# A change to a kernel

A Trainium2 kernel in Tile. Each change is traced through the code before it is run; then its result is given, and at the end why.

## The inputs

From the reference program:

~~~python
D_MODEL = 1024
BATCH = 1
SEQ = 256
DEPTH = 2
HEAD_DIM = 64
Q_BLOCK = 128
ROPE_THETA = 10000.0
EPS = 1e-6
NSA_HEADS = 8
NSA_KV_GROUPS = 2
NSA_CMP_LEN = 32
NSA_CMP_STRIDE = 16
NSA_CMP_HIDDEN = 128
NSA_SEL_LEN = 64
NSA_SEL_TOPK = 16
NSA_WINDOW = 512
FORCE_SCORE = 1e9
NSA_WIDTH = NSA_HEADS * HEAD_DIM
NSA_KV_WIDTH = NSA_KV_GROUPS * HEAD_DIM
FOX_HEADS = 8
FOX_WIDTH = FOX_HEADS * HEAD_DIM
MEM_LEN = 256
MEM_HEADS = 4
MEM_HEAD_DIM = 128
MEM_WIDTH = MEM_HEADS * MEM_HEAD_DIM
N_BRANCH = 3
IN_SPLITS = (NSA_WIDTH, 6 * NSA_KV_WIDTH, 3 * NSA_HEADS, NSA_WIDTH,
             3 * FOX_WIDTH, FOX_HEADS, FOX_WIDTH,
             MEM_WIDTH, MEM_WIDTH,
             N_BRANCH * D_MODEL)
IN_WIDTH = sum(IN_SPLITS)
kernel_name = 'hybrid_nsa_fox_memory_block'
_drawn_inputs = setup_inputs
def setup_inputs(seed: int = 0) -> dict:
    key = jax.random.key(seed)
    ks = jax.random.split(key, 24)
    f32 = jnp.float32
    L = DEPTH
    def nrm(k, shape, scale):
        return jax.random.normal(k, shape, f32) * scale
    def gain(k, shape):
        return 1.0 + 0.05 * jax.random.normal(k, shape, f32)
    cmp_in = NSA_CMP_LEN * HEAD_DIM
    return {
        'x': nrm(ks[0], (BATCH, SEQ, D_MODEL), 1.0),
        'mem': nrm(ks[1], (BATCH, MEM_LEN, D_MODEL), 1.0),
        'norm_g': gain(ks[2], (L, D_MODEL)),
        'mem_norm_g': gain(ks[3], (L, D_MODEL)),
        'w_in': nrm(ks[4], (L, D_MODEL, IN_WIDTH), D_MODEL ** -0.5),
        'nsa_q_norm': gain(ks[5], (L, HEAD_DIM)),
        'nsa_k_norm': gain(ks[6], (L, 3, HEAD_DIM)),
        'cmp_pe_k': nrm(ks[7], (L, NSA_CMP_LEN, HEAD_DIM), 0.1),
        'cmp_w1_k': nrm(ks[8], (L, cmp_in, NSA_CMP_HIDDEN), cmp_in ** -0.5),
        'cmp_w2_k': nrm(ks[9], (L, NSA_CMP_HIDDEN, HEAD_DIM), NSA_CMP_HIDDEN ** -0.5),
        'cmp_pe_v': nrm(ks[10], (L, NSA_CMP_LEN, HEAD_DIM), 0.1),
        'cmp_w1_v': nrm(ks[11], (L, cmp_in, NSA_CMP_HIDDEN), cmp_in ** -0.5),
        'cmp_w2_v': nrm(ks[12], (L, NSA_CMP_HIDDEN, HEAD_DIM), NSA_CMP_HIDDEN ** -0.5),
        'fox_q_norm': gain(ks[13], (L, HEAD_DIM)),
        'fox_k_norm': gain(ks[14], (L, HEAD_DIM)),
        'fox_f_bias': jax.random.uniform(ks[15], (L, FOX_HEADS), f32, 1.0, 4.0),
        'mem_q_norm': gain(ks[16], (L, MEM_HEAD_DIM)),
        'mem_k_norm': gain(ks[17], (L, MEM_HEAD_DIM)),
        'w_mem_kv': nrm(ks[18], (L, D_MODEL, 2 * MEM_WIDTH), D_MODEL ** -0.5),
        'w_branch_a': nrm(ks[19], (L, NSA_WIDTH, D_MODEL), NSA_WIDTH ** -0.5),
        'w_branch_b': nrm(ks[20], (L, FOX_WIDTH, D_MODEL), FOX_WIDTH ** -0.5),
        'w_branch_m': nrm(ks[21], (L, MEM_WIDTH, D_MODEL), MEM_WIDTH ** -0.5),
        'w_out': nrm(ks[22], (L, D_MODEL, D_MODEL), D_MODEL ** -0.5),
    }
def setup_inputs(seed=0):
    import zlib
    import numpy as np
    out = dict(_drawn_inputs(seed))
    spreads = {}
    factors = {'norm_g': 3.022,
     'mem_norm_g': 8.0,
     'nsa_q_norm': 8.0,
     'nsa_k_norm': 8.0,
     'cmp_pe_k': 8.0,
     'cmp_pe_v': 4.378,
     'fox_q_norm': 8.0,
     'fox_k_norm': 8.0,
     'mem_q_norm': 8.0,
     'mem_k_norm': 8.0}
    for name, (base, spread) in spreads.items():
        noise = np.random.default_rng([zlib.crc32(name.encode()), seed]).standard_normal(out[name].shape)
        drawn = base * np.exp(spread * noise) if base else spread * noise
        out[name] = __import__('jax').numpy.asarray(drawn.astype(out[name].dtype))
    for name, factor in factors.items():
        out[name] = (out[name] * factor).astype(out[name].dtype)
    return out
~~~

## The kernel

This version passes the check below. Parts that the changes do not touch are left out, as marked.

~~~python
from contextlib import ExitStack
import numpy as np
import concourse.bass as bass
import concourse.tile as tile
from concourse import mybir
from concourse._compat import with_exitstack
F32 = mybir.dt.float32
F32R = mybir.dt.float32r
BF16 = mybir.dt.bfloat16
AF = mybir.ActivationFunctionType
ALU = mybir.AluOpType
AXX = mybir.AxisListType.X
D = 1024
T = 256
NT = 2
NEG = -1e30
EPS = 1e-6
C_Q, C_K1, C_K2, C_SA = 0, 512, 1024, 1304
C_FQ, C_FK, C_FV, C_F, C_SB = 1816, 2328, 2840, 3352, 3360
C_MQ, C_SM, C_MG = 3872, 4384, 4896
def shape_constants():
# ... lines 22 to 27 left out
    ident = np.eye(128, dtype=np.float32)
    p = np.arange(128)
    ntri = -(p[:, None] <= p[None, :]).astype(np.float32)
    even = (p[:, None] == 2 * np.arange(64)[None, :]).astype(np.float32)
    odd = (p[:, None] == 2 * np.arange(64)[None, :] + 1).astype(np.float32)
    t = np.arange(T).reshape(NT, 128).T
# ... lines 34 to 41 stand in the diff
    cm = np.where(p[None, :] <= p[:, None], 0.0, NEG).astype(np.float32)
    cstb = np.concatenate([ident, cm], 1).astype(ml_dtypes.bfloat16)
# ... lines 44 to 49 stand in the diff
    sb = ctx.enter_context(tc.tile_pool(name="sb", bufs=1))
    ps = ctx.enter_context(tc.tile_pool(name="ps", bufs=1, space=bass.MemoryType.PSUM))
    def S(shape, tag, bufs=1, dt=F32):
        return sb.tile(shape, dt, tag=tag, name=tag, bufs=bufs)
    def bank(tag, bufs):
# ... lines 55 to 61 stand in the diff
    def stream():
        def mkv(l):
            return split_rows(I["w_mem_kv"][l], 0, 512) + split_rows(I["w_mem_kv"][l], 512, 512)
        out = mkv(0)
        for l in range(2):
# ... lines 67 to 83 stand in the diff
                out += mkv(1)
# ... lines 85 to 96 stand in the diff
            v, n = raw.rearrange("p (k f) -> p k f", k=2), sum(c.shape[1] for c in spec)
        c0 = 0
        for c in spec:
            nc.sync.dma_start(v[:, :, c0:c0 + c.shape[1]], c.rearrange("(k p) f -> p k f", p=128))
            c0 += c.shape[1]
        loaded.append((v, n))
    def split_w():
        if len(parts) == len(W):
            return
        v, n = loaded[len(parts)]
# ... lines 107 to 112 stand in the diff
    used = [0]
    def next_w():
        q = used[0]
        used[0] += 1
        while len(parts) < min(q + 1 + LEAD, len(W)):
            while len(loaded) < min(len(parts) + RAW, len(W)) and len(loaded) <= len(parts):
                load_w()
            split_w()
        return parts[q]
    clock = [0]
    conts, units, pipe = [], [], [None, None]
    def later(d, fn):
        conts.append((clock[0] + d, fn))
    def tick():
        clock[0] += 1
        t_, p_ = pipe
        pipe[1], pipe[0] = t_, None
        if t_:
            t_.transpose()
        if p_:
            p_.product()
        if units:
            u_ = units.pop(0)
            u_.scores()
            pipe[0] = u_
        due = [c for c in conts if c[0] <= clock[0]]
        conts[:] = [c for c in conts if c[0] > clock[0]]
        for _, fn in due:
            fn()
    done_ = set()
    def mark(k):
        done_.add(k)
    def need(k):
        for _ in range(60):
# ... lines 147 to 150 left out
    def gemm_steps(act, pp, g, last, consume):
        hi, lo = act[:2]
        wh, wl, n = next_w()
        for t in range(NT):
            ts = slice(t * 128, (t + 1) * 128)
            o_ = pp[t][:, :n]
            for k in range(2):
                kg = g * 2 + k
# ... lines 159 to 164 left out
    def gemm(act, kk, consume, between=None):
        pp = [pmm(), pmm()]
        for g in range(kk // 2):
            gemm_steps(act, pp, g, g == kk // 2 - 1, consume)
            if between:
                between(g)
    cst = S([128, cst_d.shape[1]], "cst")
# ... lines 172 to 181 stand in the diff
    load_w()
    load_w()
    off = [0]
    def take(n):
        off[0] += n
        return cst[:, off[0] - n:off[0]]
    ident = take(128)
    cos = take(128).rearrange("p (t d) -> p t d", t=2)
    sin = take(128).rearrange("p (t d) -> p t d", t=2)
# ... lines 191 to 201 stand in the diff
        evq[0] += 1
        if evq[0] % 2:
            nc.scalar.activation(dst, src, AF.Copy)
        else:
            nc.vector.tensor_copy(dst, src)
    def b3(ap, nh, w):
        return ap[:, :, None].to_broadcast([ap.shape[0], nh, w])
    def heads(p, n):
        return p.rearrange("p (h d) -> p h d", h=n)
    def rstd_of(ss, width, tag, scale=1.0):
# ... lines 212 to 218 left out
    def ss_heads(src, nh, w, scale=1.0):
        sq = T2()[:, :nh * w]
        ss = S([128, 8], "ss", bufs=6)[:, :nh]
        nc.scalar.activation(sq, src, AF.Square, scale=scale)
        nc.vector.tensor_reduce(ss, heads(sq, nh), axis=AXX, op=ALU.add)
# ... lines 224 to 235 stand in the diff
        for k in range(4):
            nc.tensor.transpose(q[:, k * 128:(k + 1) * 128], src[:, k * 128:(k + 1) * 128], ident)
        ts = slice(t * 128, (t + 1) * 128)
        split_evac(hi[:, k0:k0 + 4, ts], lo[:, k0:k0 + 4, ts], q.rearrange("p (k t) -> p k t", k=4), scale)
    def rope(dst, src, nh, Ct, St):
        tmp = heads(T2()[:, :nh * 64], nh)
        nc.vector.tensor_tensor(dst, src, Ct, op=ALU.mult)
        nc.vector.tensor_tensor(tmp[:, :, 0:32], src[:, :, 32:64], St[:, :, 0:32], op=ALU.mult)
        nc.vector.tensor_tensor(tmp[:, :, 32:64], src[:, :, 0:32], St[:, :, 32:64], op=ALU.mult)
        nc.gpsimd.tensor_tensor(dst, dst, tmp, op=ALU.add)
# ... lines 246 to 253 stand in the diff
        mT = act_pair(8, "aT")
        rm = []
        for t in range(NT):
# ... lines 257 to 263 stand in the diff
                    later(1 + 2 * t + k0 // 4, f)
                else:
                    f()
# ... lines 267 to 277 left out
        if spread:
            later(5, stats)
        else:
# ... lines 281 to 289 stand in the diff
            def s1():
                kn = T2()[:, :512]
                nc.vector.tensor_tensor(heads(kn, 4), heads(p, 4), b3(r, 4, 128), op=ALU.mult)
                def s2():
# ... lines 294 to 304 stand in the diff
    class Out:
        def __init__(self, per_o, dv, done):
            self.per_o, self.dv, self.done, self.left = per_o, dv, done, per_o
            self.O = None
# ... lines 309 to 312 left out
    class Unit:
        def __init__(self, nk, qs, ks, vs, out, o0, causal):
            self.nk, self.qs, self.ks, self.vs, self.out, self.o0, self.causal = nk, qs, ks, vs, out, o0, causal
            self.nh = 512 // nk
        def scores(self):
            nh, nk = self.nh, self.nk
            sp = pS().rearrange("p (h k) -> p h k", h=nh)
# ... lines 320 to 328 left out
            for h in range(nh):
                nc.scalar.activation(self.P[:, h * nk:(h + 1) * nk], sp[:, h, :], AF.Exp, bias=m[:, h:h + 1])
        def transpose(self):
# ... lines 332 to 338 stand in the diff
            for h in range(self.nh):
                for kb in range(nkb):
                    b = h * nkb + kb
                    nc.tensor.matmul(O[:, self.o0 + h, :], self.PT[:, b * 128:(b + 1) * 128], self.vs[h](kb),
                                     start=(kb == 0), stop=(kb == nkb - 1))
            self.out.left -= self.nh
            if self.out.left == 0:
                self.out.done(O)
    def attn_units(t, qT, kT, V, nheads, dv, causal, done):
        nk = T if (t == 1 or not causal) else 128
        nh = 512 // nk
        per_o = 4 if dv == 64 else 2
        res = []
        for o0 in range(0, nheads, per_o):
            out = Out(per_o, dv, lambda O, o0=o0: done(o0, per_o, O))
            for h0 in range(o0, o0 + per_o, nh):
                hs = range(h0, h0 + nh)
# ... lines 356 to 361 stand in the diff
    for t in range(NT):
        nc.sync.dma_start(x[t], I["x"][0, t * 128:(t + 1) * 128, :])
    nc.sync.dma_start(cst[:, 128:], cst_d[:, 128:])
    nc.sync.dma_start(cstb, cstb_d)
    for l in range(2):
        sm = S([128, 264], "smallp")
        g4 = sm[:, 0:256].rearrange("p (a d) -> p a d", a=4)
        nc.sync.dma_start(sm[:, 0:64], bcast(I["nsa_q_norm"], 128, l * 64, 64))
# ... lines 370 to 377 stand in the diff
        nc.sync.dma_start(gcol[0:64, 0:1], col("fox_q_norm"))
        nc.sync.dma_start(gcol[0:64, 1:2], col("fox_k_norm"))
        nc.sync.dma_start(gcol[:, 2:3], col("mem_q_norm"))
# ... lines 381 to 383 left out
        for i, nm in enumerate(("k", "v")):
# ... lines 385 to 387 left out
        mg = S([128, 1], "mg")
# ... lines 389 to 403 left out
        hT = act_pair(8, "aT")
        def norm_x():
            for t in range(NT):
                xn = S([128, D], "t4", bufs=2)
                ss = S([128, 1], "ssx", bufs=4)
# ... lines 409 to 416 stand in the diff
        later(1, norm_x)
        need("mem")
# ... lines 419 to 432 stand in the diff
            def s1():
                nc.vector.tensor_tensor(kr, kr, b3(r, 2, 64), op=ALU.mult)
# ... lines 435 to 455 stand in the diff
                for t in range(NT):
                    for a in range(2):
# ... lines 458 to 460 left out
            for g in range(2):
                src = q[:, g * 128:(g + 1) * 128].rearrange("p (n c) -> p c n", c=8)
# ... lines 463 to 474 left out
        def forget():
# ... lines 476 to 494 left out
            def s2():
                cp = pT()
                nc.tensor.matmul(cp[:, 0:8], ntri, lf[:, 0, :], start=True, stop=True)
                nc.tensor.matmul(cp[:, 8:16], ntri, lf[:, 1, :], start=True, stop=False)
                nc.tensor.matmul(cp[:, 8:16], nones, lf[:, 0, :], start=False, stop=True)
# ... lines 500 to 506 stand in the diff
            rope(qr, heads(p, 8), 8, tb(Ct[:, t, 0, :], 8), tb(St[:, t, 0, :], 8))
            def s1():
                qp = T2()[:, :512].rearrange("p (j g d) -> p j g d", j=4, g=2)
                for g in range(2):
                    nc.vector.tensor_tensor(qp[:, :, g, :], qr[:, g * 4:g * 4 + 4, :], b3(r[:, g * 4:g * 4 + 4], 4, 64),
                                            op=ALU.mult)
                def s2():
# ... lines 514 to 527 stand in the diff
            def s1():
                q = pT()
                nc.tensor.transpose(q[:, 0:60], ch, ident[0:60, 0:60])
                hs = S([128, 30], "cmphs", bufs=2)
                nc.vector.tensor_reduce(hs, q[:, 0:60].rearrange("p (a n) -> p n a", a=2), axis=AXX, op=ALU.add)
                th = S([128, 30], "cmpth", bufs=2)
# ... lines 534 to 546 left out
            def key(sT):
                kp = pT()
                nc.tensor.matmul(kp[0:30, 0:64], sT, w2[:, 0, :], start=True, stop=True)
                kk = S([30, 64], "ckk")
# ... lines 551 to 555 left out
                def s4():
                    kn = S([30, 2, 64], "ckn")
                    for g in range(2):
                        nc.vector.scalar_tensor_tensor(kn[:, g, :], kk, r, g4[0:30, 1, :], op0=ALU.mult, op1=ALU.mult)
# ... lines 560 to 583 stand in the diff
                cc = half * 8 + c
                nc.tensor.matmul(hp[0:60, 0:128], Lhl[i][:, cc, 0:60], wh[:, c, :], start=(cc == 0), stop=False,
                                 skip_group_check=True)
                nc.tensor.matmul(hp[0:30, 0:128], Lhl[i][:, cc, 0:30], wl[:, c, :], start=False, stop=(cc == 15),
# ... lines 588 to 603 stand in the diff
                nc.vector.tensor_reduce(m, sm_, axis=AXX, op=ALU.max)
                nc.vector.tensor_scalar(m, m, -1e29, None, op0=ALU.max)
                nc.vector.tensor_tensor(sm_, sm_, b3(m, 8, 15), op=ALU.subtract)
                self.e = S([128, 8, 16], "ce")
                nc.gpsimd.memset(self.e, 0.0)
                nc.scalar.activation(self.e[:, :, 0:15], sm_, AF.Exp)
# ... lines 610 to 616 stand in the diff
                    nc.vector.tensor_tensor(e, e, b3(d, 8, 16), op=ALU.mult)
                norm()
            def transpose(self):
                q = pT()
                nc.tensor.transpose(q[:, 0:128], self.e.rearrange("p h n -> p (h n)"), ident)
# ... lines 622 to 644 stand in the diff
        def on_fqk(dst, is_q):
            def f(t, p):
# ... lines 647 to 665 left out
                    later(2 + t, lambda: s2(4))
                later(1, s1)
# ... lines 668 to 689 stand in the diff
                need(("o" + key, l, t))
                nc.gpsimd.tensor_tensor(os_[t], os_[t], sg[:, t, :], op=ALU.mult)
                def g():
                    to_T(res, os_[t], t, 0)
                    mark(("oT" + key, l, t))
                later(1, g)
            for t in range(NT):
                f(t)
            return res
        def simple(qT, kT_, V_, nheads, dv, causal, key):
            os_ = [S([128, 512], "o", bufs=2) for t in range(NT)]
            for t in range(NT):
                def done(h0, nh, O, t=t):
                    rd = S([128, 4], "rd", bufs=4)[:, :nh]
                    nc.vector.reciprocal(rd, O[:, :, dv])
                    nc.vector.tensor_tensor(heads(os_[t], nheads)[:, h0:h0 + nh, :], O[:, :, 0:dv], b3(rd, nh, dv),
                                            op=ALU.mult)
                    if h0 + nh == nheads:
                        mark(("o" + key, l, t))
                units.extend(attn_units(t, qT, kT_, V_, nheads, dv, causal, done))
            return os_
        def merge_gate():
            th = [S([128, NT, 512], "t4", bufs=2) for n in range(2)]
# ... lines 713 to 717 left out
        def branch(i, act, th, key):
            need(("oT" + key, l, 0))
            need(("oT" + key, l, 1))
            for n in range(2):
                def f(t, p, n=n):
                    uv, tn = u[:, t, n * 512:(n + 1) * 512], th[n][:, t]
                    if i == 0:
                        nc.vector.scalar_tensor_tensor(uv, tn, 1.0, p, op0=ALU.add, op1=ALU.mult)
                    else:
                        nc.vector.scalar_tensor_tensor(tn, tn, 1.0, p, op0=ALU.add, op1=ALU.mult)
                        nc.gpsimd.tensor_tensor(uv, uv, tn, op=ALU.add)
# ... lines 729 to 739 stand in the diff
                z = T2()[:, :512]
                nc.vector.tensor_tensor(heads(z, 4), heads(p, 4), b3(r, 4, 128), op=ALU.mult)
                def s2():
# ... lines 743 to 761 stand in the diff
        uT = act_pair(8, "aT")
        branch(2, om_, th, "m")
        pp = [[pmm() for t in range(NT)] for n in range(2)]
        def on_out(n):
            def f(t, p):
                ns = slice(n * 512, (n + 1) * 512)
                nc.vector.tensor_tensor(x[t][:, ns], p, x[t][:, ns], op=ALU.add)
                if l == 1:
                    nc.sync.dma_start(out_d[0, t * 128:(t + 1) * 128, ns], x[t][:, ns])
            return f
        for n, g in ((0, 0), (0, 1), (1, 0), (1, 1), (0, 2), (0, 3), (1, 2), (1, 3)):
            gemm_steps(uT, pp[n], g, g == 3, on_out(n))
            if l == 0 and (n, g) == (1, 1):
                mrow, gbm = mem_load()
# ... lines 776 to 800 left out
~~~

## The check

Each version is built for the chip and then run in the instruction-level simulator with its race detector on. The run must end, and the outputs must be finite and agree with the reference within bounds. A version can fail by a data race, a semaphore race, a deadlock, NaN or inf, wrong values, a read of memory that it has not written, or a refusal by the build. The simulator fills memory that was never written with NaN and refuses most reads of bytes that still belong to an earlier tile. Tile gives a tile its slot at its first write; tiles of one tag take their slots in the order in which the code first writes them, while other ready work may be reordered; a deadlock over slots is found when the kernel is built. The race detector takes semaphore waits and drains, with what follows from them, as order. Queue order serves between TensorE's matmuls and transposes, except in the row-tile case below; on another engine it does not order a compute instruction's write after an earlier compute instruction's read, whatever the distance. It also counts as data races, when nothing orders them, two engines on one PSUM bank and 32-partition quadrant, reads included; two matmuls from different row tiles of one tiling mode into one bank and quadrant; and two Pool instructions in which different Q7 cores both read or both write the same 16 partitions, the cores being counted from each operand's start partition. A wait on an engine's compute instruction covers its earlier compute instructions. Most reads of SBUF or PSUM bytes last written under another tensor's name are refused, padding included.

## Change 1, to the kernel above

~~~diff
--- before.py
+++ after.py
@@ -34,8 +34,8 @@
     n = np.arange(15)
     cmask = np.where(16 * n[None, None, :] + 31 <= t[:, :, None], 0.0, NEG).astype(np.float32)
     rows = np.arange(128)
-    r, g = rows // 32, (rows // 16) % 2
-    bmask = 0.5 * ((g * 4 + r)[:, None] == np.arange(8)[None, :]).astype(np.float32)
+    g = (rows // 16) % 2
+    bmask = 0.5 * (g[:, None] == np.arange(2)[None, :]).astype(np.float32)
     parts = [ident, cos2, sin2, ntri, even, odd, cmask, bmask]
     cst = np.concatenate([a.reshape(128, -1) for a in parts], 1).astype(np.float32)
     import ml_dtypes
@@ -44,6 +44,7 @@
     return np.ascontiguousarray(cst), np.ascontiguousarray(cstb)
 def bcast(ap, parts, offset, n):
     return bass.AP(tensor=ap.tensor, offset=ap.offset + offset, ap=[[0, parts], [1, n]])
+ZB = True
 @with_exitstack
 def hybrid_kernel(ctx: ExitStack, tc, I, cst_d, cstb_d, out_d):
     nc = tc.nc
@@ -55,7 +56,7 @@
         return lambda: ps.tile([128, 512], F32, tag=tag, name=tag, bufs=bufs)
     pmm, pS, pT, pO = bank("mm", 4), bank("S", 1), bank("T", 2), bank("O", 1)
     def T2():
-        return S([128, 520], "t2", bufs=6)
+        return S([128, 520], "t2", bufs=5)
     def split_rows(w, c0, n):
         k = w.shape[0]
         return [[w[r:r + 256, c0:c0 + n]] for r in range(0, k, 256)]
@@ -67,17 +68,21 @@
             w = I["w_in"][l]
             out += split_rows(w, C_K1, 512)
             out += [a + b for a, b in zip(split_rows(w, C_K2, 280), split_rows(w, C_F, 8))]
-            out += split_rows(w, C_Q, 512)
+            out += split_rows(w, C_Q, 512) + [a + ["grd"] for a in split_rows(w, C_SA, 512)]
             cw = [[I[f"cmp_w1_{nm}"][l][r:r + 1024, :]] for nm in ("k", "v") for r in (0, 1024)]
             for a, b in zip(split_rows(w, C_FK, 512), cw):
                 out += [a, b]
-            for c in ( C_FQ, C_FV, C_SA, C_MQ, C_SB, C_SM, C_MG, C_MG + 512):
+            for c in (C_FQ, C_FV, C_MQ, C_SB, C_SM, C_MG, C_MG + 512):
                 out += split_rows(w, c, 512)
             for i, nm in enumerate("abm"):
                 if i:
                     out += split_rows(w, C_MG + i * D, 512) + split_rows(w, C_MG + i * D + 512, 512)
                 for n in (0, 512):
-                    out += split_rows(I[f"w_branch_{nm}"][l], n, 512)
+                    wb = I[f"w_branch_{nm}"][l]
+                    if i == 0:
+                        out += [[wb[g * 256 + r:g * 256 + r + 128, n:n + 512] for g in range(2)] for r in (0, 128)]
+                    else:
+                        out += split_rows(wb, n, 512)
             o0, o1 = split_rows(I["w_out"][l], 0, 512), split_rows(I["w_out"][l], 512, 512)
             out += o0[:2] + o1[:2] + o0[2:] + o1[2:]
             if l == 0:
@@ -85,12 +90,18 @@
         return out
     W = stream()
     loaded, parts = [], []
-    RAW, LEAD, WB = 4, 1, 2
+    RAW, LEAD, WB = 3, 1, 2
     def load_w():
         if len(loaded) == len(W):
             return
-        spec = W[len(loaded)]
+        spec = [c for c in W[len(loaded)] if c != "grd"]
         raw = S([128, 1024], "wraw", bufs=RAW)
+        if spec[0].shape[0] == 128:
+            v, n = raw.rearrange("p (k f) -> p k f", k=2), 512
+            for g, c in enumerate(spec):
+                nc.sync.dma_start(v[g * 64:(g + 1) * 64], c.rearrange("(k d) f -> d k f", d=64))
+            loaded.append((v, n))
+            return
         if spec[0].shape[0] == 1024:
             v, n = raw.rearrange("p (k f) -> p k f", k=8), 128
         else:
@@ -107,6 +118,14 @@
         k = v.shape[1]
         wh = S([128, 1024], "whi", bufs=WB, dt=F32R).rearrange("p (k f) -> p k f", k=k)
         wl = S([128, 1024], "wlo", bufs=WB, dt=F32R).rearrange("p (k f) -> p k f", k=k)
+        if "grd" in W[len(parts)]:
+            for j in range(2):
+                src = v[:, j].rearrange("p (g r d) -> p g r d", g=2, r=4)
+                h_, l_ = [w_[:, j].rearrange("p (r g d) -> p g r d", g=2, r=4) for w_ in (wh, wl)]
+                nc.scalar.activation(h_, src, AF.Copy)
+                nc.vector.tensor_tensor(l_, src, h_.bitcast(F32), op=ALU.subtract)
+            parts.append((wh, wl, n))
+            return
         nc.scalar.activation(wh[:, :, :n], v[:, :, :n], AF.Copy)
         nc.vector.tensor_tensor(wl[:, :, :n], v[:, :, :n], wh[:, :, :n].bitcast(F32), op=ALU.subtract)
         parts.append((wh, wl, n))
@@ -172,10 +191,15 @@
     cstb = S([128, 256], "cstb", dt=BF16)
     identb, cmb = cstb[:, 0:128], cstb[:, 128:256]
     mrow0 = S([128, NT, D], "big")
-    gb0 = S([128, D], "gb")
-    for c in (0, 512):
+    def gain_rows(ap, offset):
+        h = [S([128, 512], tag, bufs=2) for tag in ("PTh", "PTl")]
+        for i in range(2):
+            nc.sync.dma_start(h[i], bcast(ap, 128, offset + i * 512, 512))
+        return h
+    gb0 = [S([128, 512], tag, bufs=2) for tag in ("PTh", "PTl")]
+    for i, c in enumerate((0, 512)):
         nc.sync.dma_start(mrow0[:, 0, c:c + 512], I["mem"][0, 0:128, c:c + 512])
-        nc.sync.dma_start(gb0[:, c:c + 512], bcast(I["mem_norm_g"], 128, c, 512))
+        nc.sync.dma_start(gb0[i], bcast(I["mem_norm_g"], 128, c, 512))
         if c == 0:
             nc.scalar.dma_start(cst[:, 0:128], cst_d[:, 0:128])
     nc.sync.dma_start(mrow0[:, 1], I["mem"][0, 128:256, :])
@@ -191,11 +215,10 @@
     ntri = take(128)
     sel = [take(64), take(64)]
     cmask = take(30).rearrange("p (t n) -> p t n", t=2)
-    bmask = take(8)
+    bmask = take(2)
     mhalf = S([128, 16], "mhalf")
     nc.gpsimd.memset(mhalf, -0.5)
-    nones = S([128, 128], "nones")
-    nc.gpsimd.memset(nones, -1.0)
+    nones = ntri[:, 127:128].to_broadcast([128, 128])
     x = [S([128, D], f"x{t}") for t in range(NT)]
     evq = [0]
     def evac(dst, src):
@@ -224,12 +247,12 @@
         return ss
     def split_evac(hi, lo, src, scale=1.0):
         nc.scalar.activation(hi, src, AF.Copy, scale=scale)
-        if scale == 1.0:
+        if isinstance(scale, float) and scale == 1.0:
             nc.vector.tensor_tensor(lo, src, hi.bitcast(F32), op=ALU.subtract)
         else:
             nc.vector.scalar_tensor_tensor(lo, src, scale, hi.bitcast(F32), op0=ALU.mult, op1=ALU.subtract)
     def act_pair(kk, tag):
-        return (S([128, kk, T], tag + "h", bufs=2, dt=F32R), S([128, kk, T], tag + "l", bufs=2, dt=F32R))
+        return [S([128, kk * T], tag + hl, bufs=2, dt=F32R).rearrange("p (k t) -> p k t", k=kk) for hl in "hl"]
     def to_T(dst, src, t, k0, scale=1.0):
         hi, lo = dst[:2]
         q = pT()
@@ -246,8 +269,8 @@
     def tb(ap, nh):
         return ap[:, None, :].to_broadcast([128, nh, 64])
     def mem_load():
-        mrow, gb = S([128, NT, D], "big"), S([128, D], "gb")
-        nc.sync.dma_start(gb, bcast(I["mem_norm_g"], 128, D, D))
+        mrow = S([128, NT, D], "big")
+        gb = gain_rows(I["mem_norm_g"], D)
         nc.sync.dma_start(mrow, I["mem"][0].rearrange("(t p) d -> p t d", p=128))
         return mrow, gb
     def mem_norm(mrow, gb, spread):
@@ -257,7 +280,7 @@
             xn = S([128, D], "t4", bufs=2)
             for k0 in (0, 4):
                 ks = slice(k0 * 128, k0 * 128 + 512)
-                nc.vector.tensor_tensor(xn[:, ks], mrow[:, t, ks], gb[:, ks], op=ALU.mult)
+                nc.vector.tensor_tensor(xn[:, ks], mrow[:, t, ks], gb[k0 // 4], op=ALU.mult)
                 def f(xn=xn, t=t, k0=k0):
                     to_T(mT, xn[:, k0 * 128:k0 * 128 + 512], t, k0)
                 if spread:
@@ -281,9 +304,8 @@
             stats()
         return mT, rm
     def mem_kv(l, mT, rm):
-        KT = S([128, 4, T], "mKT")
-        V = S([128, NT, 4, 129], "mV")
-        nc.gpsimd.memset(V[:, :, :, 128:129], 2.0)
+        KT = [S([128, 4, T], f"mK{i}", dt=F32R) for i in range(2)]
+        V = [S([128, NT, 512], f"mV{i}", dt=F32R) for i in range(2)]
         def on_k(t, p):
             ss = ss_heads(p, 4, 128, scale=rm[t])
             r = rstd_of(ss, 128, "rmk", rm[t])
@@ -294,11 +316,13 @@
                     q = pT()
                     for h in range(4):
                         nc.tensor.transpose(q[:, h * 128:(h + 1) * 128], kn[:, h * 128:(h + 1) * 128], ident)
-                    evac(KT[:, :, t * 128:(t + 1) * 128], q.rearrange("p (h t) -> p h t", h=4))
+                    ts = slice(t * 128, (t + 1) * 128)
+                    split_evac(KT[0][:, :, ts], KT[1][:, :, ts], q.rearrange("p (h t) -> p h t", h=4))
                 later(1 + t, s2)
             later(1, s1)
         def on_v(t, p):
-            nc.scalar.activation(V[:, t, :, 0:128], heads(p, 4), AF.Copy, scale=rm[t])
+            nc.scalar.activation(V[0][:, t], p, AF.Copy, scale=rm[t])
+            nc.vector.scalar_tensor_tensor(V[1][:, t], p, rm[t], V[0][:, t].bitcast(F32), op0=ALU.mult, op1=ALU.subtract)
         gemm(mT, 8, on_k)
         gemm(mT, 8, on_v)
         return KT, V
@@ -332,7 +356,7 @@
             q = pT()
             for b in range(4):
                 nc.tensor.transpose(q[:, b * 128:(b + 1) * 128], self.P[:, b * 128:(b + 1) * 128], ident)
-            self.PT = S([128, 512], "PT", bufs=2)
+            self.PT = S([128, 512], "PTh", bufs=2)
             evac(self.PT, q)
         def product(self):
             O, nkb = self.out.tile(), self.nk // 128
@@ -356,6 +380,62 @@
                 res.append(Unit(nk, [lambda h=h: qT(h, t) for h in hs], [lambda h=h: kT(h, nk) for h in hs],
                                 [lambda kb, h=h: V(h, kb) for h in hs], out, h0 - o0, causal))
         return res
+    class OutT:
+        def __init__(self, n, done):
+            self.left, self.done, self.O = n, done, None
+        def add(self, cols, lhsT, rhs):
+            first = self.O is None
+            if first:
+                self.O = pO()
+            nc.tensor.matmul(self.O[:, cols], lhsT, rhs, start=first, stop=False, skip_group_check=True)
+        def close(self):
+            self.left -= 1
+            if self.left == 0:
+                self.done(self.O)
+    class UnitT:
+        def __init__(self, groups, score, gate, value, out, cols):
+            self.groups, self.score, self.gate, self.value, self.out, self.cols = groups, score, gate, value, out, cols
+        def scores(self):
+            n = self.groups
+            w = 512 // n
+            bank_ = pS()
+            self.score(bank_)
+            sp = bank_.rearrange("p (h k) -> p h k", h=n)
+            m = S([128, 4], "m", bufs=4)[:, :n]
+            nc.vector.tensor_reduce(m, sp, axis=AXX, op=ALU.max, negate=True)
+            self.P = S([128, 512], "P", bufs=2)
+            d = S([128, 4], "d", bufs=4)[:, :n]
+            for h in range(n):
+                nc.scalar.activation(self.P[:, h * w:(h + 1) * w], sp[:, h, :], AF.Exp, bias=m[:, h:h + 1],
+                                     accum_out=d[:, h:h + 1])
+            nc.vector.reciprocal(d, d)
+            if self.gate is not None:
+                g = self.gate()
+                dg = d if len(g.shape) == 2 else heads(d, g.shape[1])
+                nc.vector.tensor_tensor(dg, dg, g, op=ALU.mult)
+            P3 = heads(self.P, n)
+            nc.gpsimd.tensor_tensor(P3, P3, b3(d, n, w), op=ALU.mult)
+        def transpose(self):
+            q = pT()
+            for b in range(2):
+                for j in range(2):
+                    o_ = (b * 2 + j) * 128
+                    i_ = (j * 2 + b) * 128
+                    nc.tensor.transpose(q[:, o_:o_ + 128], self.P[:, i_:i_ + 128], ident)
+            self.PT = [S([128, 512], tag, bufs=2, dt=F32R) for tag in ("PTh", "PTl")]
+            split_evac(self.PT[0], self.PT[1], q)
+        def product(self):
+            for b in range(2):
+                vh, vl = self.value(b)
+                ph, pl = [x_[:, b * 256:(b + 1) * 256] for x_ in self.PT]
+                self.out.add(self.cols, vh, ph)
+                self.out.add(self.cols, vh, pl)
+                self.out.add(self.cols, vl, ph)
+            self.out.close()
+    Vp = [S([128, 2, NT, 192], f"Vp{i}", dt=F32R) for i in range(2)]
+    kcT = [S([128, 2, 16], f"kcT{i}", dt=F32R) for i in range(2)]
+    for z_ in Vp + kcT:
+        nc.gpsimd.memset(z_.bitcast(F32) if ZB else z_, 0.0)
     mT, rm = mem_norm(mrow0, gb0, False)
     load_w()
     load_w()
@@ -370,8 +450,7 @@
         nc.sync.dma_start(sm[:, 64:256], bcast(I["nsa_k_norm"], 128, l * 192, 192))
         fbias = sm[:, 256:264]
         nc.sync.dma_start(fbias, bcast(I["fox_f_bias"], 128, l * 8, 8))
-        gb = S([128, D], "gb")
-        nc.sync.dma_start(gb, bcast(I["norm_g"], 128, l * D, D))
+        gb = gain_rows(I["norm_g"], l * D)
         gcol = S([128, 4], "gcol")
         nc.gpsimd.memset(gcol, 1.0)
         col = lambda name: I[name][l:l + 1, :].rearrange("a p -> p a")
@@ -409,8 +488,10 @@
                 nc.scalar.activation(xn, x[t], AF.Square, accum_out=ss)
                 r = rstd_of(ss, D, "rx")
                 def f(t=t, xn=xn, r=r):
-                    nc.vector.scalar_tensor_tensor(xn, x[t], r, gb, op0=ALU.mult, op1=ALU.mult)
                     for k0 in (0, 4):
+                        ks = slice(k0 * 128, k0 * 128 + 512)
+                        nc.vector.scalar_tensor_tensor(xn[:, ks], x[t][:, ks], r, gb[k0 // 4],
+                                                       op0=ALU.mult, op1=ALU.mult)
                         later(1 + k0 // 4 + t, lambda k0=k0: to_T(hT, xn[:, k0 * 128:k0 * 128 + 512], t, k0))
                 later(1 + t, f)
             later(5, lambda: mark(("h", l)))
@@ -419,14 +500,12 @@
         mKT, mV = mem_kv(l, mT, rm)
         done_.discard("mem")
         need(("h", l))
-        ksT, kwT = S([128, T], "ksT"), S([128, T], "kwT")
-        Vs, Vw = S([128, NT, 2, 65], "Vs"), S([128, NT, 2, 65], "Vw")
-        nc.gpsimd.memset(Vs[:, :, :, 64:65], 4.0)
-        nc.gpsimd.memset(Vw[:, :, :, 64:65], 4.0)
+        KH = S([128, 2, 2, T], "KH", dt=F32R)
+        KL = S([128, 2, T], "KL", dt=F32R)
         kcr = S([128, NT, 2, 2, 64], "kcr")
         gat = S([128, NT, 8, 3], "gat")
         fz = S([128, NT, 8], "fz")
-        def rope_k(t, p, i, kT_):
+        def rope_k(t, p, i):
             r = rstd_of(ss_heads(p, 2, 64), 64, "rk")
             kr = heads(T2()[:, :128], 2)
             rope(kr, heads(p, 2), 2, tb(Ct[:, t, i, :], 2), tb(St[:, t, i, :], 2))
@@ -435,21 +514,32 @@
                 def s2():
                     q = pT()
                     nc.tensor.transpose(q[:, 0:128], kr.rearrange("p h d -> p (h d)"), ident)
-                    evac(kT_[:, t * 128:(t + 1) * 128], q[:, 0:128])
+                    ts = slice(t * 128, (t + 1) * 128)
+                    for g in range(2):
+                        gs, os_ = slice(g * 64, (g + 1) * 64), slice(64 - g * 64, 128 - g * 64)
+                        nc.scalar.activation(KH[gs, g, i - 1, ts], q[gs, 0:128], AF.Copy)
+                        nc.vector.tensor_copy(KH[os_, g, i - 1, ts], q[gs, 0:128])
+                        nc.vector.tensor_tensor(KL[gs, i - 1, ts], q[gs, 0:128], KH[gs, g, i - 1, ts].bitcast(F32),
+                                                op=ALU.subtract)
                 later(1 + t, s2)
             later(1, s1)
+        def put_v(t, p, br):
+            hi, lo = [heads(v[:, br, t, :], 3)[:, 0:3:2, :] for v in Vp]
+            nc.scalar.activation(hi, heads(p, 2), AF.Copy)
+            nc.vector.tensor_tensor(lo, heads(p, 2), hi.bitcast(F32), op=ALU.subtract)
         def on_k1(t, p):
             nc.scalar.activation(kcr[:, t, 1], heads(p[:, 128:256], 2), AF.Copy)
-            nc.scalar.activation(Vs[:, t, :, 0:64], heads(p[:, 384:512], 2), AF.Copy)
-            rope_k(t, p[:, 256:384], 1, ksT)
+            put_v(t, p[:, 384:512], 0)
+            rope_k(t, p[:, 256:384], 1)
             rope(kcr[:, t, 0], heads(p[:, 0:128], 2), 2, tb(cos[:, t, :], 2), tb(sin[:, t, :], 2))
         def on_k2(t, p):
-            nc.scalar.activation(Vw[:, t, :, 0:64], heads(p[:, 128:256], 2), AF.Copy)
+            put_v(t, p[:, 128:256], 1)
             nc.scalar.activation(gat[:, t], p[:, 256:280].rearrange("p (h c) -> p h c", c=3), AF.Tanh, scale=0.5)
             nc.vector.tensor_tensor(fz[:, t], p[:, 280:288], fbias, op=ALU.add)
-            rope_k(t, p[:, 0:128], 2, kwT)
+            rope_k(t, p[:, 0:128], 2)
         gemm(hT, 8, on_k1)
-        Lhl = [S([128, 16, 60], f"Lhl{i}", dt=F32R) for i in range(2)]
+        Lhl = [S([128, 1024], tag, bufs=2, dt=F32R)[:, :960].rearrange("p (c n) -> p c n", c=16)
+               for tag in ("oTh", "oTl")]
         def compress_in(i):
             q = pT()
             for g in range(2):
@@ -500,7 +590,7 @@
                 nc.vector.tensor_copy(ncs.rearrange("p t h -> p (t h)"), cp[:, 0:16])
             later(2, s2)
         later(1, forget)
-        nqT = S([128, 4, T], "nqT")
+        QA = S([128, 2, 4, T], "big", dt=F32R)
         def on_q(t, p):
             r = rstd_of(ss_heads(p, 8, 64), 64, "rq", scale=0.125)
             qr = heads(T2()[:, :512], 8)
@@ -514,14 +604,47 @@
                     q = pT()
                     for j in range(4):
                         nc.tensor.transpose(q[:, j * 128:(j + 1) * 128], qp[:, j].rearrange("p g d -> p (g d)"), ident)
-                    evac(nqT[:, :, t * 128:(t + 1) * 128], q.rearrange("p (j t) -> p j t", j=4))
-                    mark(("q", l, t))
+                    q = q.rearrange("p (j t) -> p j t", j=4)
+                    ts = slice(t * 128, (t + 1) * 128)
+                    for g in range(2):
+                        gs, os_ = slice(g * 64, (g + 1) * 64), slice(64 - g * 64, 128 - g * 64)
+                        nc.scalar.activation(QA[gs, g, :, ts], q[gs], AF.Copy)
+                        nc.vector.tensor_tensor(QA[os_, g, :, ts], q[gs], QA[gs, g, :, ts].bitcast(F32),
+                                                op=ALU.subtract)
                 later(1 + t, s2)
             later(1, s1)
         gemm(hT, 8, on_q)
-        kcT = S([128, 32], "kcT")
-        Vc = S([128, 8, 64], "Vc")
-        nc.gpsimd.memset(kcT, 0.0)
+        def on_silu(dst):
+            def f(_, p):
+                th = T2()[:, :512]
+                nc.scalar.activation(th, p, AF.Tanh, scale=0.5)
+                nc.vector.scalar_tensor_tensor(dst(_), th, 1.0, p, op0=ALU.add, op1=ALU.mult)
+            return f
+        def silu_path():
+            sg = S([128, NT, 512], "sg", bufs=2)
+            gemm(hT, 8, on_silu(lambda t: sg[:, t, :]))
+            return sg
+        def silu_path_T():
+            sg = S([128, 4, T], "sg", bufs=2)
+            hi, lo = hT
+            pp = [pmm(), pmm()]
+            for q in range(4):
+                wh, wl, _ = next_w()
+                for j in range(4):
+                    o_ = pp[j // 2][:, (j % 2) * 256:(j % 2 + 1) * 256]
+                    for k in range(2):
+                        kg = q * 2 + k
+                        ch, cl = [w_[:, k, j * 128:(j + 1) * 128] for w_ in (wh, wl)]
+                        nc.tensor.matmul(o_, ch, hi[:, kg, :], start=(kg == 0 and j % 2 == 0), stop=False,
+                                         skip_group_check=True)
+                        nc.tensor.matmul(o_, ch, lo[:, kg, :], start=False, stop=False, skip_group_check=True)
+                        nc.tensor.matmul(o_, cl, hi[:, kg, :], start=False, stop=(kg == 7), skip_group_check=True)
+                    if q == 3 and j % 2:
+                        on_silu(lambda i: sg[:, 2 * i:2 * i + 2, :].rearrange("p j t -> p (j t)"))(j // 2, pp[j // 2])
+                tick()
+            return sg
+        sgA = silu_path_T()
+        Vc = S([128, 2, 64], "Vc")
         def compress_out(i, hp):
             ch = S([60, 128], "cmph", bufs=2)
             nc.scalar.activation(ch, hp[0:60, 0:128], AF.Copy)
@@ -560,24 +683,20 @@
                     def s5():
                         q2 = pT()
                         nc.tensor.transpose(q2[:, 0:30], kn.rearrange("p g d -> p (g d)"), ident[0:30, 0:30])
-                        for g in range(2):
-                            nc.vector.tensor_copy(kcT[g * 64:(g + 1) * 64, g * 16:g * 16 + 15],
-                                                  q2[g * 64:(g + 1) * 64, g * 15:g * 15 + 15])
-                        mark(("kc", l))
+                        split_evac(kcT[0][:, :, 0:15], kcT[1][:, :, 0:15], heads(q2[:, 0:30], 2))
                     later(1, s5)
                 later(1, s4)
             def value(sT):
                 vp = pT()
                 nc.tensor.matmul(vp[:, 0:64], sT.rearrange("p r g n -> p (r g n)"), w2[:, 1, :], start=True, stop=True)
-                nc.vector.tensor_tensor(Vc, vp[:, 0:64][:, None, :].to_broadcast([128, 8, 64]), b3(bmask, 8, 64),
+                nc.vector.tensor_tensor(Vc, vp[:, 0:64][:, None, :].to_broadcast([128, 2, 64]), b3(bmask, 2, 64),
                                         op=ALU.mult)
-                mark(("vc", l))
             later(1, s1)
         cbox = []
         def compress_step(j):
             i, half = divmod(j, 2)
             if half == 0:
-                cbox[:] = [pO()]
+                cbox[:] = [pmm()]
             hp = cbox[0]
             wh, wl, _ = next_w()
             for c in range(8):
@@ -588,16 +707,18 @@
                                  skip_group_check=True)
             if half:
                 compress_out(i, hp)
-        oa = [S([128, 512], "o", bufs=2) for t in range(NT)]
         class Cmp:
-            def __init__(self, t):
-                self.t = t
+            def __init__(self, t, out):
+                self.t, self.out = t, out
             def scores(self):
                 t = self.t
                 sp = pS()[:, 0:128].rearrange("p (h n) -> p h n", n=16)
-                for r in range(4):
-                    nc.tensor.matmul(sp[:, 2 * r:2 * r + 2, :].rearrange("p h n -> p (h n)"),
-                                     nqT[:, r, t * 128:(t + 1) * 128], kcT, start=True, stop=True)
+                ts = slice(t * 128, (t + 1) * 128)
+                for g in range(2):
+                    gs = slice(g * 64, (g + 1) * 64)
+                    for r in range(4):
+                        nc.tensor.matmul(sp[:, 2 * r + g, :], QA[:, g, r, ts], kcT[0][:, g, :], start=True, stop=False)
+                        nc.tensor.matmul(sp[:, 2 * r + g, :], QA[gs, g, r, ts], kcT[1][gs, g, :], start=False, stop=True)
                 sm_ = S([128, 8, 15], "csm")
                 nc.vector.tensor_tensor(sm_, sp[:, :, 0:15], cmask[:, t, None, :].to_broadcast([128, 8, 15]), op=ALU.add)
                 m = S([128, 8], "cm")
@@ -610,7 +731,7 @@
                 def norm():
                     e, d = self.e, S([128, 8], "cd")
                     nc.vector.tensor_reduce(d, e, axis=AXX, op=ALU.add)
-                    nc.vector.tensor_scalar(d, d, 0.5, 4.0, op0=ALU.max, op1=ALU.mult)
+                    nc.vector.tensor_scalar(d, d, 0.5, None, op0=ALU.max)
                     nc.vector.reciprocal(d, d)
                     nc.vector.tensor_tensor(heads(d, 4), heads(d, 4), gat[:, t, :, 0].rearrange("p (g r) -> p r g", g=2),
                                             op=ALU.mult)
@@ -622,23 +743,51 @@
                 self.eT = S([128, 128], "eT")
                 evac(self.eT, q[:, 0:128])
             def product(self):
-                oc = pO()
-                nc.tensor.matmul(oc, self.eT, Vc.rearrange("p h d -> p (h d)"), start=True, stop=True)
-                nc.vector.tensor_tensor(oa[self.t], oa[self.t], oc, op=ALU.add)
-                mark(("oa", l, self.t))
-        def nsa_done(t, bi):
-            def done(h0, nh, O):
-                rd = S([128, 4], "rd", bufs=4)
-                nc.vector.reciprocal(rd, O[:, :, 64])
-                nc.vector.tensor_tensor(rd, rd, gat[:, t, h0:h0 + 4, bi + 1], op=ALU.mult)
-                ov = heads(oa[t], 8)[:, h0:h0 + 4, :]
-                if bi == 0:
-                    nc.vector.tensor_tensor(ov, O[:, :, 0:64], b3(rd, 4, 64), op=ALU.mult)
-                else:
-                    tm = heads(T2()[:, :256], 4)
-                    nc.vector.tensor_tensor(tm, O[:, :, 0:64], b3(rd, 4, 64), op=ALU.mult)
-                    nc.gpsimd.tensor_tensor(ov, ov, tm, op=ALU.add)
-            return done
+                for r in range(4):
+                    rs = slice(r * 32, (r + 1) * 32)
+                    self.out.add(slice(r * 128, (r + 1) * 128), Vc[rs].rearrange("p g d -> p (g d)"), self.eT[rs])
+                self.out.close()
+        oa_ = act_pair(4, "oT")
+        def nsa_units(t):
+            ts = slice(t * 128, (t + 1) * 128)
+            def done(O):
+                pr = T2()[:, :512]
+                p3 = heads(pr, 4)
+                nc.vector.scalar_tensor_tensor(p3, heads(O, 4), 0.25, sgA[:, :, ts], op0=ALU.mult, op1=ALU.mult)
+                split_evac(oa_[0][:, :, ts], oa_[1][:, :, ts], p3)
+                mark(("oTa", l, t))
+            out = OutT(5 if t == 0 else 9, done)
+            res = []
+            for br in ((None,) if t == 0 else (0, 1)):
+                for g in range(2):
+                    for r0 in (0, 2):
+                        gs = slice(g * 64, (g + 1) * 64)
+                        def score(bank_, br=br, g=g, r0=r0, gs=gs):
+                            if br is None:
+                                md, n = heads(bank_, 4), 4
+                                kh, kl = KH[:, g, :, 0:128], KL[gs, :, 0:128]
+                            else:
+                                md, n = heads(bank_, 2)[:, :, 128:256], 2
+                                kh, kl = KH[:, g, br, :], KL[gs, br, :]
+                            nc.tensor.matmul(md, identb, cmb[:, None, :].to_broadcast([128, n, 128]),
+                                             start=True, stop=False, skip_group_check=True)
+                            for j in range(2):
+                                o_ = bank_[:, j * 256:(j + 1) * 256]
+                                nc.tensor.matmul(o_, QA[:, g, r0 + j, ts], kh, start=False, stop=False,
+                                                 skip_group_check=True)
+                                nc.tensor.matmul(o_, QA[gs, g, r0 + j, ts], kl, start=False, stop=(j == 1),
+                                                 skip_group_check=True)
+                        h0 = g * 4 + r0
+                        if br is None:
+                            gate = lambda h0=h0: gat[:, t, h0:h0 + 2, 1:3]
+                            value = lambda b, g=g: [v[:, b, 0, g * 64:g * 64 + 128] for v in Vp]
+                        else:
+                            gate = lambda h0=h0, br=br: gat[:, t, h0:h0 + 2, 1 + br]
+                            value = lambda b, g=g, br=br: [v[:, br, b, g * 64:g * 64 + 128] for v in Vp]
+                        res.append(UnitT(4 if br is None else 2, score, gate, value, out,
+                                         slice(r0 * 128, (r0 + 2) * 128)))
+            res.append(Cmp(t, out))
+            return res
         fqT, fkT = S([65, 8, T], "fqT"), S([65, 8, T], "fkT")
         fV = S([128, NT, 8, 65], "fV")
         nc.gpsimd.memset(fV[:, :, :, 64:65], 2.0)
@@ -668,22 +817,9 @@
             return f
         gemm(hT, 8, on_fqk(fkT, False), between=compress_step)
         for t in range(NT):
-            for bi, (kT_, V_) in enumerate(((ksT, Vs), (kwT, Vw))):
-                units.extend(attn_units(
-                    t, lambda h, t: nqT[(h // 4) * 64:(h // 4 + 1) * 64, h % 4, t * 128:(t + 1) * 128],
-                    lambda h, nk, kT_=kT_: kT_[(h // 4) * 64:(h // 4 + 1) * 64, 0:nk],
-                    lambda h, kb, V_=V_: V_[:, kb, h // 4, :], 8, 64, True, nsa_done(t, bi)))
-        units.extend([Cmp(0), Cmp(1)])
+            units.extend(nsa_units(t))
         gemm(hT, 8, on_fqk(fqT, True))
         gemm(hT, 8, lambda t, p: nc.scalar.activation(fV[:, t, :, 0:64], heads(p, 8), AF.Copy))
-        def silu_path():
-            sg = S([128, NT, 512], "sg", bufs=2)
-            def f(t, p):
-                th = T2()[:, :512]
-                nc.scalar.activation(th, p, AF.Tanh, scale=0.5)
-                nc.vector.scalar_tensor_tensor(sg[:, t, :], th, 1.0, p, op0=ALU.add, op1=ALU.mult)
-            gemm(hT, 8, f)
-            return sg
         def finish(os_, sg, key):
             res = act_pair(4, "oT")
             def f(t):
@@ -729,11 +865,9 @@
                     if i == 2:
                         later(2 if n == 0 else 1, lambda: to_T(uT, uv, t, n * 4, 0.5))
                 gemm(act, 4, f)
-        sg = silu_path()
-        oa_ = finish(oa, sg, "a")
         ob = simple(lambda h, t: fqT[:, h, t * 128:(t + 1) * 128], lambda h, nk: fkT[:, h, 0:nk],
                     lambda h, kb: fV[:, kb, h, :], 8, 64, True, "b")
-        mqT = S([128, 4, T], "mqT")
+        mq = [S([128, 4, T], f"mq{i}", dt=F32R) for i in range(2)]
         def on_mq(t, p):
             r = rstd_of(ss_heads(p, 4, 128), 128, "rmk")
             def s1():
@@ -743,19 +877,40 @@
                     q = pT()
                     for h in range(4):
                         nc.tensor.transpose(q[:, h * 128:(h + 1) * 128], z[:, h * 128:(h + 1) * 128], ident)
-                    nc.scalar.activation(mqT[:, :, t * 128:(t + 1) * 128], q.rearrange("p (h t) -> p h t", h=4),
-                                         AF.Copy, scale=mg)
+                    ts = slice(t * 128, (t + 1) * 128)
+                    split_evac(mq[0][:, :, ts], mq[1][:, :, ts], q.rearrange("p (h t) -> p h t", h=4), mg)
                 later(1 + t, s2)
             later(1, s1)
         gemm(hT, 8, on_mq)
         sg = silu_path()
         ob_ = finish(ob, sg, "b")
-        om = simple(lambda h, t: mqT[:, h, t * 128:(t + 1) * 128], lambda h, nk: mKT[:, h, 0:nk],
-                    lambda h, kb: mV[:, kb, h, :], 4, 128, False, "m")
-        sg = silu_path()
+        sgM = silu_path_T()
+        om_ = act_pair(4, "oT")
+        def mem_units():
+            res = []
+            for h0 in (0, 2):
+                def done(O, h0=h0):
+                    pr = T2()[:, :512]
+                    nc.vector.scalar_tensor_tensor(heads(pr, 2), heads(O, 2), 0.5, sgM[:, h0:h0 + 2, :],
+                                                   op0=ALU.mult, op1=ALU.mult)
+                    split_evac(om_[0][:, h0:h0 + 2, :], om_[1][:, h0:h0 + 2, :], heads(pr, 2))
+                    mark(("oTm", l, h0 // 2))
+                out = OutT(2, done)
+                for j in range(2):
+                    h = h0 + j
+                    def score(bank_, h=h):
+                        for t in range(NT):
+                            ts = slice(t * 128, (t + 1) * 128)
+                            o_ = bank_[:, t * 256:(t + 1) * 256]
+                            for i_, (a, b) in enumerate(((0, 0), (1, 0), (0, 1))):
+                                nc.tensor.matmul(o_, mq[a][:, h, ts], mKT[b][:, h, :], start=(t == 0 and i_ == 0),
+                                                 stop=(i_ == 2), skip_group_check=True)
+                    value = lambda b, h=h: [v[:, b, h * 128:(h + 1) * 128] for v in mV]
+                    res.append(UnitT(2, score, None, value, out, slice(j * 256, (j + 1) * 256)))
+            return res
+        units.extend(mem_units())
         th = merge_gate()
         branch(0, oa_, th, "a")
-        om_ = finish(om, sg, "m")
         th = merge_gate()
         branch(1, ob_, th, "b")
         th = merge_gate()
~~~

### Trace

1. The hunks in order.
   - `shape_constants`: `bmask` shrinks from 8 columns to 2.
   - `ZB`; tag `t2` goes from 6 slots to 5.
   - `stream`: C_SA moves behind C_Q with a "grd" marker, and the first branch weights come as 128-row pieces.
   - `load_w`/`split_w`: RAW goes from 4 to 3, with a permuted load and a permuted split.
   - Gain rows become two 512-wide halves under tags `PTh`/`PTl`.
   - `nones` becomes a broadcast column of `ntri`.
   - `split_evac` takes a tensor scale; `act_pair` becomes flat.
   - `mem_kv`: KT and V become F32R hi/lo pairs.
   - New `OutT`, `UnitT`, and persistent `Vp`, `kcT`.
   - `KH`, `KL`, `QA` (tag `big`); `Lhl` moves to tags `oTh`/`oTl`.
   - `silu_path_T`; the compress accumulator moves from `pO` to `pmm`.
   - `Cmp` scores and product are rewritten; `nsa_units` and `mem_units` are added.

2. Does the permuted weight order match the permuted activations? "grd" turns columns (g r d) into (r g d), so chunk j of `silu_path_T` holds head pair r=j with partitions g*64+d. The branch load places `wb[g*256 + r + k*64 + d]` at partition g*64+d, plane k. With r=0 and 128, planes 0..3 are heads 0..3 of each group, the layout of `oa_[.., r, t]`. The indices agree.

3. Is the `nones` column all -1? `ntri` is -(p <= col), and at column 127 every p from 0 to 127 qualifies. It is.

4. Zero fill: who writes the middle of `Vp`? `memset(z_.bitcast(F32) ...)` covers all 192 columns under the tile's own name, and `put_v` writes blocks 0 and 2. The slice `g*64:g*64+128` gives [V0|0] for g=0 and [0|V1] for g=1, so O is indexed [g*64+d, (r,t)]. Column 15 of `kcT` stays zero, since `s5` writes 0:15 only. No unwritten byte is read.

5. Hi/lo operands. For g=0, `QA[0:64]` is hi and `QA[64:128]` is lo; `KH` holds hi in both halves, and `KL[gs]` adds hi times lo. For g=1 the halves swap. For `kcT`, `kn` is written for both g from the same `kk`, so both partition halves of `q2` hold the same key. Each VectorE subtraction here takes one PSUM input and one SBUF input, which the Trainium skill allows. The values agree.

6. `UnitT` with t=0: four groups of 128, (j, branch). The transpose sends block (j*2+b) to (b*2+j), so `PT[:, b*256:(b+1)*256]` is branch b with heads j=0,1, and it meets `v[:, b, 0, ...]`. The gate is [128,2,2] against `heads(d, 2)`. With t=1 there are two groups of 256 keys, b is the key block, and the gate is [128,2]. Shapes agree.

7. Accumulation flags in `OutT`: `start=first` only on the first matmul in the bank. Later column ranges find cleared bits and overwrite, then accumulate, which is the idiom the Trainium skill's PSUM page gives. Flags close.

8. PSUM slots. During the `fkT` gemm, two `pp` banks and at most two compress banks are live: 4 of 4 `mm`. The `pO` bank for t=1 is first written after `done(O)` of t=0. No cycle there.

9. Slots of `oT`: per layer Lhl, oa_, ob_, om_ use two slots. `om_` is first written in ticks of the merge gate, while `oa_` is still to be read by `branch(0, oa_, ...)`. Could this be a deadlock? The branch-0 matmuls need weights, `oa_` and `mm` banks, none of which depends on `om_`. Two `pr` tiles hold at most 2 of 5 `t2` slots and the branch takes none. Other ready work may pass the waiting write. There is no printed cycle, only a modest risk.

10. Timing of `Cmp(0)`: it is now the fifth unit. The key chain starts after compress step 1, and the units start two weight steps later. The lines between `s1` and `key` are left out, so the exact tick is not seen; the names s1 to s5 fit before the fifth unit. Nothing printed fails.

11. Row tiles in `UnitT.scores`: `QA[gs, ...]` against `KL[gs, ...]` is K=64 at start partition g*64. Inside one unit g is fixed, so only one row tile of the 64-row mode writes the bank; the others are K=128. Between units the `S` bank is read by Exp. Closed.

12. `Cmp.scores`: g=0 issues K=64 at row 0, g=1 at row 64, into one bank. Between the last of g=0 and the first of g=1 stands a K=128 matmul, which is a different mode and occupies all rows. Whether that orders them is not settled by the lines; it remains possible trouble.

13. `Cmp.product`: `for r in range(4)`, with `rs = slice(r * 32, (r + 1) * 32)`, `self.out.add(slice(r*128, ...), Vc[rs]..., self.eT[rs])`. Trip r=0: lhsT is [32,128] at partitions 0..31, rhs is [32,128], output O[0:128, 0:128]. Trip r=1: partitions 32..63, output columns 128..255. Trip r=3: partitions 96..127, columns 384..511. Each has K=32, M=128, so the mode is the same and the row tiles are 0, 32, 64 and 96. All four write one 2 KiB bank of `pO`, over all four quadrants.

14. Is there any order between these four? They are consecutive on TensorE, with no matmul of another shape and no wait between. Their columns differ, yet the Trainium skill's PSUM page states that different row tiles may not access one PSUM bank at the same time, that software must synchronise them, and that such writes raise the collision error. The skill's TensorE page adds that small-K matmuls on distinct row groups start within about 4 ns of each other, so they overlap. Tile gives two TensorE instructions queue order only, and names this very case as the exception. The old product was a single K=128 matmul, `self.eT` against all of `Vc`, so the hazard is new. The check lists it as a data race.

15. `mem_units`: all K=128, with no row tiles. `value` slices 128 columns per head, and the `oTm` marks are 0 and 1, which match `need`. Closed.

16. Weighing. The row-tile conflict in `Cmp.product` occurs for each t of each layer on every schedule, since nothing separates the four matmuls. The `Cmp.scores` pair and the `oT` slots are only possible faults. A data race is to be expected, reported at the compressed branch's product.

Verdict before the run: it fails with a data race (chance of passing: 10 in 100).

### Result

The version failed with a data race.

~~~text
PsumBankConflict: PSUM bank conflict (core 0): PE WRITE(S_1525) and the earlier PE WRITE(S_1525) both use PSUM bank 6, partitions 0-31, and nothing orders them: the earlier instruction is PE instruction #664 and engine PE is only synchronized with PE instructions through #636. PSUM collision: two Tensor Engine matmuls from different row tiles (stationary operands at SBUF partitions 0 and 64, tiling mode 64x128) write the same PSUM bank quadrant (partitions 0-127 and 0-127) without ordering. The PE array runs different row tiles of one tiling mode concurrently; on trn2 this is NRT error 1004 (PSUM_COLLISION) at 4 or more fp32 columns per matmul and silently wrong sums at 1-2 columns.
Prior Instruction I-1533 :  PE Matmult out=[dt.float32@S_1525_set+96:[[512, 128], [1, 16]]] in=[dt.float32r@kcT1_83_set:[[32, 64], [1, 16]], dt.float32r@big_723_set+768:[[2048, 64], [1, 128]]] start_tensor_calc=False stop_tensor_calc=True tile_size=(64, 128) tile_position=(0, 0) 
Current Instruction I-1535 :  PE Matmult out=[dt.float32@S_1525_set+16:[[512, 128], [1, 16]]] in=[dt.float32r@kcT1_83_set+2064:[[32, 64], [1, 16]], dt.float32r@big_723_set+132096:[[2048, 64], [1, 128]]] start_tensor_calc=False stop_tensor_calc=True tile_size=(64, 128) tile_position=(64, 0) 
~~~

## Trying a fix

The message names the pair that step 12 left open. I-1533 writes S_1525+96, columns of 2*3+0, from kcT1 rows 0 to 63; I-1535 writes +16, columns of 2*0+1, from rows 64 to 127. Both come from `QA[gs, g, r, ts]` with `kcT[1][gs, g, :]`, mode 64x128, one bank. The K=128 matmul between them brings no order: PE is synchronized only through #636, the earlier write is #664. One repair is to remove the row tiles here. `split_evac` fills both halves of `kcT[1]` with the same key, so all 128 rows give (hi+lo) times the low key. `Cmp.product` has the same slip with four 32-row tiles, as steps 13 and 14 say; a block-diagonal right operand makes it one K=128 matmul.

~~~diff
--- before.py
+++ after.py
@@ -716,8 +716,7 @@
                 ts = slice(t * 128, (t + 1) * 128)
                 for g in range(2):
-                    gs = slice(g * 64, (g + 1) * 64)
                     for r in range(4):
                         nc.tensor.matmul(sp[:, 2 * r + g, :], QA[:, g, r, ts], kcT[0][:, g, :], start=True, stop=False)
-                        nc.tensor.matmul(sp[:, 2 * r + g, :], QA[gs, g, r, ts], kcT[1][gs, g, :], start=False, stop=True)
+                        nc.tensor.matmul(sp[:, 2 * r + g, :], QA[:, g, r, ts], kcT[1][:, g, :], start=False, stop=True)
                 sm_ = S([128, 8, 15], "csm")
                 nc.vector.tensor_tensor(sm_, sp[:, :, 0:15], cmask[:, t, None, :].to_broadcast([128, 8, 15]), op=ALU.add)
@@ -741,10 +740,11 @@
                 q = pT()
                 nc.tensor.transpose(q[:, 0:128], self.e.rearrange("p h n -> p (h n)"), ident)
-                self.eT = S([128, 128], "eT")
-                evac(self.eT, q[:, 0:128])
-            def product(self):
+                self.eT = S([128, 512], "PTh", bufs=2)
+                nc.gpsimd.memset(self.eT, 0.0)
                 for r in range(4):
                     rs = slice(r * 32, (r + 1) * 32)
-                    self.out.add(slice(r * 128, (r + 1) * 128), Vc[rs].rearrange("p g d -> p (g d)"), self.eT[rs])
+                    nc.vector.tensor_copy(self.eT[rs, r * 128:(r + 1) * 128], q[rs, 0:128])
+            def product(self):
+                self.out.add(slice(0, 512), Vc.rearrange("p g d -> p (g d)"), self.eT)
                 self.out.close()
         oa_ = act_pair(4, "oT")
~~~

Both places then issue only K=128 matmuls, so no two row tiles meet in a bank; the zeros outside each 32-row block keep the head sums apart. `Cmp` takes one of the two `PTh` slots, as every other unit does, and the `eT` tile goes, so space shrinks. `Cmp` comes last, so all 512 columns of its bank are already written. What may still show is a hidden fault: the timing of the compressed keys. Chance of passing: 66 in 100.

The patched version passed the check.

The pass confirms that the low term at K=128 removes the reported pair; the patched version was not run on a chip. The patch cures the fault, since no two row tiles meet in either bank. In each `Cmp`, a Pool memset and four VectorE copies take the place of one `evac`. That hunk rests on the rule alone, since no run tested it by itself.

## Why change 1 failed

The deciding rule is in the check: queue order does not serve between row tiles of one tiling mode that write one bank and quadrant. Before the change, `Cmp.scores` used all 128 rows of `nqT` against a `kcT` with zeros off its two group blocks, and `Cmp.product` was one K=128 matmul, so neither had row tiles.

On a chip the message predicts error 1004 at this width, and the PSUM page asks software to synchronise row tiles. Whether the K=128 matmul between would keep the scores pair apart is not settled there, and not run.

The trace in hindsight. The outcome was foreseen, by the wrong pair. Steps 13 and 14 decided it on `Cmp.product`, while the run stopped at `Cmp.scores`, which a unit issues before its product.

Step 16 is false twice: "The `Cmp.scores` pair and the `oT` slots are only possible faults", where the scores pair is the one reported; and "reported at the compressed branch's product", where it was reported at the scores. Step 12 had the right pair and left it open; the result settles that the detector takes no order from the K=128 matmul.

The product conflict of steps 13 and 14 breaks the same rule with four adjacent K=32 tiles, but no run reached it. The patched version lacks it. Its pass also settles the timing doubt of step 10, which rested on left-out lines; the `oT` slot doubt of step 9 was settled when change 1 was built and reached the simulator.

To carry over. When a change slices a matmul's contraction to part of the partitions, list the row tile of every write into each PSUM bank and quadrant, look for a wait between writes from different row tiles of one tiling mode, and do not count a full-K matmul in between as order for this detector.
